# A change to a kernel

A Trainium2 kernel in raw Bass. Each change is traced through the code before it is run; then its result is given, and at the end why.

## The inputs

From the reference program:

~~~python
D_MODEL = 1024
BATCH = 1
SEQ = 128
DEPTH = 2
DEC_BATCH = 1
DEC_SEQ = 256
PAST_LEN = 128
GRID_W = 64
HA = 4
DHA = 64
A_W = HA * 2 * DHA
POOL_WINDOWS = (2, 4, 8, 16)
POOL_G = 4
POOL_GC = 128
POOL_W = POOL_G * POOL_GC
HC = 8
KVC = 2
REPC = HC // KVC
DHC = 64
WINDOW = 128
C_W = HC * DHC
N_BRANCH = 3
BRANCH_W = 512
QBLK = 128
SPLITS = (A_W, A_W, A_W, POOL_W, C_W, KVC * DHC, KVC * DHC)
IN_W = sum(SPLITS)
ROPE_BASE = 10000.0
ROT_HALF = 32
D_FF = 2816
N_EXP = 8
TOP_K = 2
D_FF_E = 1408
N_DENSE = (DEPTH + 1) // 2
N_MOE = DEPTH // 2
EPS = 1e-6
NEG_INF = -1e30
kernel_name = "hybrid_diffusion_prefix_step"
F32 = jnp.float32
_drawn_inputs = setup_inputs
def setup_inputs(seed: int = 0) -> dict:
    key = jax.random.key(seed)
    ks = iter(jax.random.split(key, 40))
    def nrm(shape, scale=1.0):
        return jax.random.normal(next(ks), shape, F32) * scale
    def gain(shape):
        return 1.0 + nrm(shape, 0.05)
    D = D_MODEL
    return {
        "x_prompt": nrm((BATCH, SEQ, D)),
        "x_sample": nrm((DEC_BATCH, DEC_SEQ, D)),
        "cache_diff_k": nrm((DEC_BATCH, DEPTH, PAST_LEN, HA, 2, DHA)),
        "cache_diff_v": nrm((DEC_BATCH, DEPTH, PAST_LEN, HA, 2 * DHA)),
        "cache_win_k": nrm((DEC_BATCH, DEPTH, PAST_LEN, KVC, DHC)),
        "cache_win_v": nrm((DEC_BATCH, DEPTH, PAST_LEN, KVC, DHC)),
        "c": nrm((DEC_BATCH, D)),
        "c_ctx": nrm((D,)),
        "w_ada": nrm((DEPTH, D, 6 * D), 0.5 * D ** -0.5),
        "b_ada": nrm((DEPTH, 6 * D), 0.01),
        "norm1_g": gain((DEPTH, D)),
        "norm2_g": gain((DEPTH, D)),
        "w_in": nrm((DEPTH, D, IN_W), D ** -0.5),
        "w_gate": nrm((DEPTH, D, N_BRANCH * D), D ** -0.5),
        "lam_p": nrm((DEPTH, 4, DHA), 0.1),
        "subln_g": gain((DEPTH, 2 * DHA)),
        "w_pool": nrm((DEPTH, POOL_G, POOL_GC, POOL_GC), POOL_GC ** -0.5),
        "pool_scale": gain((DEPTH, POOL_W)),
        "sink": nrm((DEPTH, HC), 0.5),
        "w_branch": nrm((DEPTH, N_BRANCH, BRANCH_W, D), BRANCH_W ** -0.5),
        "w_out": nrm((DEPTH, D, D), D ** -0.5),
        "w_ff_gate": nrm((N_DENSE, D, D_FF), D ** -0.5),
        "w_ff_up": nrm((N_DENSE, D, D_FF), D ** -0.5),
        "w_ff_down": nrm((N_DENSE, D_FF, D), D_FF ** -0.5),
        "w_router": nrm((N_MOE, D, N_EXP), D ** -0.5),
        "w_ex_gate": nrm((N_MOE, N_EXP, D, D_FF_E), D ** -0.5),
        "w_ex_up": nrm((N_MOE, N_EXP, D, D_FF_E), D ** -0.5),
        "w_ex_down": nrm((N_MOE, N_EXP, D_FF_E, D), D_FF_E ** -0.5),
        "final_g": gain((D,)),
    }
def setup_inputs(seed=0):
    import zlib
    import numpy as np
    out = dict(_drawn_inputs(seed))
    spreads = {}
    factors = {'cache_win_k': 3.122,
     'cache_win_v': 3.073,
     'b_ada': 2.898,
     'subln_g': 4.454,
     'pool_scale': 4.079,
     'sink': 22.681,
     'norm2_g': 2.674}
    for name, (base, spread) in spreads.items():
        noise = np.random.default_rng([zlib.crc32(name.encode()), seed]).standard_normal(out[name].shape)
        drawn = base * np.exp(spread * noise) if base else spread * noise
        out[name] = __import__('jax').numpy.asarray(drawn.astype(out[name].dtype))
    for name, factor in factors.items():
        out[name] = (out[name] * factor).astype(out[name].dtype)
    return out
~~~

## The kernel

This version passes the check below. Parts that the changes do not touch are left out, as marked.

~~~python
import math
from contextlib import ExitStack
import numpy as np
import concourse.bass as bass
from concourse import mybir
F32 = mybir.dt.float32
F32R = mybir.dt.float32r
ALU = mybir.AluOpType
ACT = mybir.ActivationFunctionType
X = mybir.AxisListType.X
P = 128
D = 1024
KD = D // P
DEPTH = 2
BLK = 3
T = BLK * P
# ... lines 17 to 61 left out
def shape_constants():
    ident = np.eye(P, dtype=np.float32)
# ... lines 64 to 89 left out
    before = (q[:, None] < q[None, :]).astype(np.float32)
    slots = np.broadcast_to(np.arange(P, dtype=np.float32), (P, P))
    token = (q[:, None] + P * np.arange(BLK)[None, :]).astype(np.float32)
    return np.concatenate([ident, mask.reshape(P, 256), rope.reshape(P, 128), tri.reshape(P, 64),
# ... lines 94 to 98 left out
def prefix_step_kernel(nc, a, outs, const):
    y_prompt, y_sample, new_dk, new_dv, new_wk, new_wv = outs
    ctx = ExitStack()
    with ctx:
# ... lines 103 to 111 left out
        def sem(name):
            return ctx.enter_context(nc.semaphore(name))
# ... lines 114 to 129 left out
        oraw = place("oraw", [4, T])
# ... lines 131 to 136 left out
        ones = place("ones", [P])
        epsc = place("epsc", [1])
# ... lines 139 to 147 left out
        subg = place("subg", [DEPTH])
# ... lines 149 to 176 left out
        osq = at("osq", 4 * T, gbuf_at, shape=[4, T])
# ... lines 178 to 218 left out
        rope_t = at("rope_t", 256, oraw_at, shape=[2, 128])
        assert top[0] <= sb_end, (top[0], sb_end)
        assert shared + 2 * KF * T * 4 + 6144 <= sb_end
        ident = cst[:, 0:P]
        mask = cst[:, C_MASK:C_ROPE].rearrange("p (i k) -> p i k", i=2)
        rope = cst[:, C_ROPE:C_TRI].rearrange("p (b c i) -> p b c i", b=2, c=2)
        tri = cst[:, C_TRI:C_POOL]
        ps = ctx.enter_context(nc.psum_tensor("ps", [P, 8, 512], F32))
        def pair(g):
            return ps[:, 2 * g:2 * g + 2, 0:T]
        raw_in = [sem(f"raw_in{j}") for j in range(RING)]
        hi_done, lo_done, mm_done = sem("hi_done"), sem("lo_done"), sem("mm_done")
        ada_row, ada_turned, ada_read = sem("ada_row"), sem("ada_turned"), sem("ada_read")
        early_in = [sem(f"early_in{j}") for j in range(EARLY)]
        x_in, const_in, mods_ready = sem("x_in"), sem("const_in"), sem("mods_ready")
        res_done, half_done, down_m = sem("res_done"), sem("half_done"), sem("down_m")
        rstd_ready, rms_bc = sem("rstd_ready"), sem("rms_bc")
        init_in, ones_set = sem("init_in"), sem("ones_set")
        x_tr, x_ev, v_tr, v_ev = sem("x_tr"), sem("x_ev"), sem("v_tr"), sem("v_ev")
        sil_zeroed, silc_ready, pick_ready = sem("sil_zeroed"), sem("silc_ready"), sem("pick_ready")
        sqs_done, mod_done = sem("sqs_done"), sem("mod_done")
        sq_done, ssq_done, xn_done, hf_done = sem("sq_done"), sem("ssq_done"), sem("xn_done"), sem("hf_done")
        h_ready = sem("h_ready")
        win_evac, rope_done, tr_done, tr_evac = sem("win_evac"), sem("rope_done"), sem("tr_done"), sem("tr_evac")
        layer_in = [sem(f"layer_in{l}") for l in range(DEPTH)]
        poolm_in, kv_out = sem("poolm_in"), sem("kv_out")
        pool_mm, pool_ev, pooly_mm = sem("pool_mm"), sem("pool_ev"), sem("pooly_mm")
# ... lines 246 to 251 stand in the diff
        rt_done, sel_ready = sem("rt_done"), sem("sel_ready")
        mraw_in = [sem(f"mraw_in{j}") for j in range(MRAW)]
        h2_tr, h2_ev, h2_out, slotc_in, pos_mm = sem("h2_tr"), sem("h2_ev"), sem("h2_out"), sem("slotc_in"), sem("pos_mm")
        x2_tr, x2_ev, rows_mm, rows_ev = sem("x2_tr"), sem("x2_ev"), sem("rows_mm"), sem("rows_ev")
        pos_ready, gat_ready, idx_mm, idx_ready = sem("pos_ready"), sem("gat_ready"), sem("idx_mm"), sem("idx_ready")
        xr_in, xg_tr, xgh_done, xg_ready = sem("xr_in"), sem("xg_tr"), sem("xgh_done"), sem("xg_ready")
        esil_done, val_done, ht_done, ehh_done = sem("esil_done"), sem("val_done"), sem("ht_done"), sem("ehh_done")
        ehid_done, ya_ev, yv_ev, yd_out = sem("ehid_done"), sem("ya_ev"), sem("yv_ev"), sem("yd_out")
        row_ready, ymin_in = sem("row_ready"), [sem(f"ymin_in{b}") for b in range(BLK)]
        ymax_in = [sem(f"ymax_in{b}") for b in range(BLK)]
        fin_x, fin_sq, fin_std, fin_y = sem("fin_x"), sem("fin_sq"), sem("fin_std"), sem("fin_y")
        sil_done, hid_done, unit_done = sem("sil_done"), sem("hid_done"), sem("unit_done")
        y_out = sem("y_out")
        h2d = nc.dram_tensor("h2d", [T, D], F32).ap()
        yd = nc.dram_tensor("yd", [MAX_TASKS * P, D], F32).ap()
        chain_v, chain_u, chain_m = sem("chain_v"), sem("chain_u"), sem("chain_m")
        rms_done, orms_done = sem("rms_done"), sem("orms_done")
        lam_done, lam_sums, chain_p = sem("lam_done"), sem("lam_sums"), sem("chain_p")
        rt_sub, rt_exp, wrout_in = sem("rt_sub"), sem("rt_exp"), sem("wrout_in")
        chain_s = sem("chain_s")
        pool_step, down_step = sem("pool_step"), sem("down_step")
        n_init = 5 + 3 + 2
        def gate_slot(l, o, half, j):
            return BASE[l] + N_WIN + 6 * o + 3 * half + j + sum(ADA_SLOTS[2 * l + 2:2 * l + 2 + min(o, 2)])
        def branch_slot(l, o, half):
            return gate_slot(l, o, half, 2)
        def out_slot(l, j):
            return gate_slot(l, 3, 0, 0) + j
        def ada_slot(phase, i):
# ... lines 281 to 284 left out
            l, kind = (phase - 2) // 2, (phase - 2) % 2
            return gate_slot(l, kind + 1, 0, 0) - ADA_SLOTS[phase] + i
# ... lines 287 to 312 left out
        def _(sp):
# ... lines 314 to 347 left out
            for l in range(DEPTH):
# ... lines 349 to 352 left out
                for o, br in enumerate(ORDER):
                    if o:
                        modulation(2 * l + o + 1)
                    for half in range(2):
                        for j in range(2):
                            k_by_cols(gate_slot(l, o, half, j), a["w_gate"][l], KD,
# ... lines 359 to 412 left out
        def _(pool):
            pool.memset(epsc[:, :], EPS)
            pool.memset(ones[:, :], 1.0).then_inc(ones_set, 1)
# ... lines 416 to 433 left out
            for half in range(2):
                pool.dma_start(yd.rearrange("(t p) d -> p t d", p=P)[:, :, 512 * half:512 * half + 512],
                               cst[:, 0:512].unsqueeze(1).to_broadcast([P, MAX_TASKS, 512])).then_inc(yd_out, 16)
# ... lines 437 to 473 left out
        def _(pe):
# ... lines 475 to 480 left out
            def ada_product(phase, i):
# ... lines 482 to 486 left out
                for k in range(KD):
                    j = k % 4
                    mm = pe.matmul(ps[32 * j:32 * j + 32, 7, 0:256], sil32[:, k, :], w[:, k, :], start=(k < 4), stop=(k >= 4),
                                   tile_position=(0, 32 * j))
# ... lines 491 to 499 left out
            def mean_squares(i):
                for part in range(3):
# ... lines 502 to 505 left out
                    for b in range(BLK):
                        t = slice(b * P, (b + 1) * P)
                        mm = pe.matmul(ps[:, 4 + b, 0:1], macc[:, 5 + part, t] if part else ssum[:, 0, t], ones[:, 0:1],
# ... lines 509 to 511 left out
                for b in range(BLK):
                    mm = pe.matmul(ps[:, 6, b * P:(b + 1) * P], rcol[:, 1, b:b + 1].to_broadcast([P, P]), ident, start=True,
                                   stop=True)
                mm.then_inc(rms_bc, 1)
            def rot_transposes(l, ti):
# ... lines 517 to 520 left out
                for c in range(2):
                    for b in range(BLK):
                        src = kcd[:, b, c * P:(c + 1) * P] if ti == 6 else stage[:, ti % 2, b, c * P:(c + 1) * P]
                        mm = pe.transpose(ps[:, 4 + c, b * P:(b + 1) * P], src, ident)
                mm.then_inc(tr_done, 1)
            def input_projection(l):
# ... lines 527 to 557 left out
                for c in range(6):
                    mm = pe.transpose(ps[:, 4 + c // 4, (c % 4) * P:(c % 4 + 1) * P], ctxk[:, c * P:(c + 1) * P], ident)
# ... lines 560 to 574 left out
            def attention(l, kind):
                st0 = 24 * l + 12 * kind
                it0 = 36 * l + 12 * kind
                per = 1 + kind
                phase = 2 + 2 * l + kind
                def scores(t):
# ... lines 581 to 584 left out
                    q, kk = (qTA, kTA[:, h, k0:k0 + nk]) if kind == 0 else (qTC, kTC[:, h // 2, k0:k0 + nk])
                    for m in range(2):
                        r = slice(64 * m, 64 * m + 64)
# ... lines 588 to 590 left out
                def transposes(i):
# ... lines 592 to 596 left out
                    for kb in range(1 if t % 3 == 0 else 3):
                        mm = pe.transpose(ps[:, 4 + (it0 + i) % 2, kb * P:(kb + 1) * P],
                                          ebuf[:, t % 2, m, kb * P:(kb + 1) * P], ident)
                    mm.then_inc(tp_done, 1)
                def values(i):
                    t, m = i // per, i % per
                    h, qb = t // 3, t % 3
                    pe.wait_ge(pt_evac, it0 + i + 1)
                    grp = 8 * l + 4 * kind + h
                    if qb == 0 and m == 0 and grp >= 1:
                        pe.wait_ge(o_evac, grp)
                    c = slice(h * P, (h + 1) * P) if kind == 0 else slice(512 + (h // 2) * 64, 576 + (h // 2) * 64)
                    keys = [vtok[:, 0, c]] if qb == 0 else [vtok[:, 1, c], vtok[:, 2, c], ctxv[:, c]]
                    rows = slice(0, P) if kind == 0 else slice(64 * m, 64 * m + 64)
                    for kb, v in enumerate(keys):
                        mm = pe.matmul(ps[rows, 6, qb * P:(qb + 1) * P], v,
                                       pt[:, (it0 + i) % 2, kb * P:(kb + 1) * P],
                                       start=(kb == 0), stop=(kb == len(keys) - 1))
                    mm.then_inc(pv_done, 1)
                pe.wait_ge(gate_evac, 12 * l + 4 * (kind + 1))
                scores(0)
                scores(1)
                pe.wait_ge(merge_done, 6 * l + 2 * (kind + 1))
                n = 12 * per
                for i in range(n):
                    if i % per == 0 and i // per + 2 < 12:
                        scores(i // per + 2)
                    if i % per == 0 and i // per < ADA_SLOTS[phase]:
                        ada_product(phase, i // per)
                    transposes(i)
                    if i >= 1:
# ... lines 628 to 642 stand in the diff
                        mm.then_inc(half_done, 1)
                mm.then_inc(mm_done, 1)
            def branch(l, o):
                for half in range(2):
                    i = 6 * l + 2 * o + half
                    for j in range(2):
                        n = gate_slot(l, o, half, j)
                        pe.wait_ge(lo_done, split_count(n + 1))
                        if i and j == 0:
                            pe.wait_ge(gate_evac, 2 * i)
                        if o and half == 0 and j == 0:
                            pe.wait_ge(e_done, 24 * l + 12 * o)
                        wide(l, n, slot(n, KD), (hhi, hlo))
                    n = branch_slot(l, o, half)
                    pe.wait_ge(lo_done, split_count(n + 1))
                    pe.wait_ge(o_ready, 3 * l + o + 1)
                    if o:
                        pe.wait_ge(ada_read, 2 * l + o + 2)
                    if half:
                        pe.wait_ge(merge_done, i)
                    w = slot(n, 4)
                    for q in range(4):
                        for k in range(4):
                            mm = mm3(ps[:, 4 + q, 0:T], [y[:, k, q * P:(q + 1) * P] for y in w],
                                     [y[:, k, :] for y in (ohi, olo)], k == 0, k == 3)
                    mm.then_inc(mm_done, 1)
            def out_projection(l):
                pe.wait_ge(merged_ready, 2 * l + 1)
# ... lines 671 to 689 left out
            def router():
# ... lines 691 to 698 left out
                for b in range(BLK):
                    for k in range(KD):
                        mm = pe.transpose(ps[:, 2 * b + k // 4, (k % 4) * P:(k % 4 + 1) * P],
                                          macc[:, k, b * P:(b + 1) * P], ident)
                    mm.then_inc(h2_tr, 1)
                for b in range(BLK):
                    pe.wait_ge(h2_ev, b + 1)
                    for k in range(KD):
                        mm = pe.transpose(ps[:, 2 * b + k // 4, (k % 4) * P:(k % 4 + 1) * P],
                                          xT[:, k, b * P:(b + 1) * P], ident)
# ... lines 709 to 711 left out
                for b in range(BLK):
                    for c in range(b):
                        pe.matmul(ps[:, 6, b * N_EXP:(b + 1) * N_EXP], ones[:, :], rsm[:, c, 0:8],
                                  start=(c == 0), stop=False)
                    pe.matmul(ps[:, 6, b * N_EXP:(b + 1) * N_EXP], slotc[:, 0:P], rsm[:, b, 0:8], start=(b == 0), stop=True)
                for b in range(BLK):
                    mm = pe.matmul(ps[:, 6, 24:32], ones[:, :], rsm[:, b, 0:8], start=(b == 0), stop=(b == BLK - 1))
                mm.then_inc(pos_mm, 1)
                for r in range(3):
                    pe.wait_ge(x2_ev, r + 1)
                    for k in range(KD):
                        col = mods[:, 1, G2 + k, r:r + 1] if r < 2 else cols[:, 0, R_FIN + k:R_FIN + k + 1]
                        mm = pe.matmul(ps[:, 2 * r + k // 4, (k % 4) * P:(k % 4 + 1) * P], col.to_broadcast([P, P]), ident,
# ... lines 725 to 732 left out
            def rows_turned(arrived):
                pe.wait_ge(xr_in, arrived)
                for k in range(KD):
                    mm = pe.transpose(ps[:, 2 + k // 4, (k % 4) * P:(k % 4 + 1) * P], xrow[:, k * P:(k + 1) * P], ident)
                mm.then_inc(xg_tr, 1)
            def hidden_turned(c, q):
                pe.wait_ge(val_done, q * 3 + (c + 4))
                pe.wait_ge(ehid_done, q * 3 + (c + 2))
                for i in range(CHUNKS[c] // P):
                    mm = pe.transpose(ps[:, 6 + c % 2, i * P:(i + 1) * P], evalu[:, i * P:(i + 1) * P], ident)
# ... lines 743 to 833 left out
            for l in range(DEPTH):
                n = R_END if l == 0 else R_C
                mm = pe.transpose(ps[:, 6, l * P:l * P + n], vrows[0:n, l, :], ident[0:n, 0:n])
            mm.then_inc(v_tr, 1)
            pe.wait_ge(x_in, 32)
            for b in range(BLK):
                for k in range(KD):
                    mm = pe.transpose(ps[:, 2 * b + k // 4, k % 4 * P:(k % 4 + 1) * P], xtok[:, b, k * P:(k + 1) * P], ident)
# ... lines 842 to 868 left out
        def _(act):
# ... lines 870 to 885 left out
            def ada_end(phase):
                act.wait_ge(ada_turned, phase + 1)
                ada_turned_copy(ADA_AT[phase + 1] - 1).then_inc(ada_read, 1)
            def square(m0, m1):
                act.activation(macc[:, m0:m1, :], xT[:, m0:m1, :], ACT.Square).then_inc(sq_done, 1)
            def root(i):
                act.wait_ge(ssq_done, i + 1)
                act.activation(rcol[:, 0, :], ps[:, 4:4 + BLK, 0], ACT.Sqrt, scale=1.0 / D, bias=epsc[:, 0:1]).then_inc(rms_done, 1)
            def modulate(i):
                l, which = i // 2, i % 2
                sh = (SH1, SH2)[which]
                for p in range(4):
                    act.wait_ge(xn_done, 4 * i + p + 1)
                    k = 2 * p
                    for v, t in ((0, slice(P, T)), (1, slice(0, P))):
                        act.activation(macc[:, k, t], macc[:, k, t], ACT.Identity,
                                       scale=amul[:, l, which, k, v:v + 1],
                                       bias=mods[:, l, sh + k, v:v + 1]).then_inc(chain_m, 1)
# ... lines 904 to 940 left out
            def turned_evac(l, ti):
                act.wait_ge(tr_done, N_TR * l + ti + 1)
                src = ps[:, 4:6, 0:T]
                if ti < 2:
                    act.activation(qTA[:, 2 * ti:2 * ti + 2, :], src, copy, scale=DHA ** -0.5).then_inc(tr_evac, 1)
                elif ti < 4:
                    act.activation(kTA[:, 2 * ti - 4:2 * ti - 2, 0:T], src, copy).then_inc(tr_evac, 1)
                elif ti < 6:
                    act.activation(qTC[:, 2 * ti - 8:2 * ti - 6, :], src, copy, scale=DHC ** -0.5).then_inc(tr_evac, 1)
# ... lines 950 to 955 left out
            def pooling(l):
# ... lines 957 to 959 left out
                for g in range(4):
                    x = act.activation(oraw[:, g, :], ps[:, 4 + g, 0:T], copy, scale=cols[:, l, R_PS + g:R_PS + g + 1])
                    x.then_inc(chain_p, 1)
                act.wait_ge(chain_p, 4 * (l + 1))
                act.activation(ohi[:, :, :], oraw[:, :, :], copy).then_inc(oh_done, 1)
            def attention(l, kind):
                st0, it0, per, phase = 24 * l + 12 * kind, 36 * l + 12 * kind, 1 + kind, 2 + 2 * l + kind
                def exps(t):
# ... lines 968 to 971 left out
                    for m in range(2):
                        x = act.activation(ebuf[:, p, m, 0:nk], ps[:, 2 * p + m, 0:nk], ACT.Exp,
                                           bias=small[:, p, m:m + 1], accum_out=small[:, p, 2 + m:3 + m])
                    if kind == 1:
# ... lines 976 to 982 left out
                    nk = P if (i // per) % 3 == 0 else T
                    act.activation(pt[:, n % 2, 0:nk], ps[:, 4 + n % 2, 0:nk], copy).then_inc(pt_evac, 1)
                def o_copy(h):
                    act.wait_ge(pv_done, it0 + 3 * per * (h + 1))
                    act.activation(oraw[:, h, :], ps[:, 6, 0:T], copy).then_inc(o_evac, 1)
                if kind == 0:
                    act.wait_ge(kv_out, 16 * 6 * (l + 1))
                    act.wait_ge(o_ready, 3 * l + 1)
                else:
                    act.wait_ge(o_ready, 3 * l + 2)
                exps(0)
                for t in range(12):
                    if t + 1 < 12:
                        exps(t + 1)
                    if t < ADA_SLOTS[phase] and kind == 0:
                        hi(ada_slot(phase, t) + 2)
                    for m in range(per):
                        pt_copy(per * t + m)
                    if t < ADA_SLOTS[phase]:
                        ada_evac(phase, t)
                    if t % 3 == 0 and t >= 3:
                        o_copy(t // 3 - 1)
                    if t < ADA_SLOTS[phase] and kind == 1:
                        hi(ada_slot(phase, t) + 2)
                o_copy(3)
                ada_end(phase)
                act.wait_ge(o_evac, 8 * l + 4 * kind + 4)
# ... lines 1010 to 1016 stand in the diff
            def gate_out(l, o, half, j):
                n = gate_slot(l, o, half, j)
                act.wait_ge(mm_done, n + 1)
                i = 6 * l + 2 * o + half
                if i:
                    act.wait_ge(merge_done, i)
                act.activation(gbuf[:, 2 * j:2 * j + 2, :], pair(n % 2), ACT.Tanh, scale=0.5).then_inc(gate_evac, 1)
            def units():
                n0 = UNITS_AT[0]
                with act.Fori(0, N_HALF) as u:
                    def unit_hi(s):
                        act.wait_ge(raw_in[s % RING], u * (32 * UNIT // RING) + 32 * raw_turn(n0 + s))
                        act.wait_ge(mm_done, u * UNIT + (n0 + s - RING + 1))
                        used = len(DOWN[s - GU]) * D if GU <= s < UNIT else SLOT
                        act.activation(whi[:, s % RING, 0:used], raw[:, s % RING, 0:used], copy).then_inc(hi_done, 1)
                    for s in range(UNIT):
                        unit_hi(s + 2)
                        if s < GU:
                            act.wait_ge(mm_done, u * UNIT + (n0 + s + 1))
                            if s >= 2:
                                act.wait_ge(hid_done, u * GU + (s - 1))
                            act.activation(sil[:, s % 2, :], ps[:, 2 * (s % 2), 0:T], ACT.Silu).then_inc(sil_done, 1)
                    for m0, m1 in ((0, 2), (2, 4), (4, 6), (6, 7), (7, 8)):
                        act.wait_ge(unit_done, u * 8 + (8 + m1))
                        square(m0, m1)
            def expert_hi(s, q):
                n0, m = UNITS_AT[1], s % E_UNIT
# ... lines 1044 to 1072 left out
            def experts():
# ... lines 1074 to 1078 left out
                act.activation(fin[:, 0, 0:1], epsc[:, :], copy).then_inc(ya_ev, 1)
# ... lines 1080 to 1085 left out
                act.activation(fin[:, 1, 0:1], epsc[:, :], ACT.Sqrt)
                for b in range(BLK):
# ... lines 1088 to 1090 left out
                    act.activation(fin[:, 1, b:b + 1], fin[:, 0, b:b + 1], ACT.Sqrt, scale=1.0 / D, bias=epsc[:, 0:1]
# ... lines 1092 to 1099 left out
            act.dma_start(lamrow[:, :, :].rearrange("p a b c -> p (a b c)"),
                          a["lam_p"].rearrange("(o l) r d -> o (l r d)", o=1).to_broadcast([P, DEPTH * 4 * DHA])
                          ).then_inc(init_in, 16)
            act.dma_start(sinkr[:, :, :].rearrange("p l h -> p (l h)"),
                          a["sink"].rearrange("(o l) h -> o (l h)", o=1).to_broadcast([P, DEPTH * HC])
# ... lines 1105 to 1124 left out
                    root(0)
            ada_end(0)
            hi(win_slot(0, 0))
            act.wait_ge(mods_ready, 1)
            for l in range(DEPTH):
                b0 = BASE[l]
                if l:
                    root(2 * l)
                modulate(2 * l)
                for s in range(N_WIN):
                    hi(win_slot(l, s + 2))
                    input_evac(l, s)
                    if s == 2:
                        turned_evac(l, 0)
                    if s >= 2 and s - 1 in STAGED:
                        turned_evac(l, STAGED.index(s - 1))
                    if l == 0 and s == 2:
                        ada_evac(1, 0)
                    if l == 0 and s == 3:
                        ada_end(1)
                turned_evac(l, 6)
                turned_evac(l, 7)
                pooling(l)
                for o in range(3):
                    if o:
                        attention(l, o - 1)
                    for half in range(2):
# ... lines 1152 to 1157 stand in the diff
                    k = slice(4 * half, 4 * half + 4)
                    act.wait_ge(mm_done, gate_slot(l, 2, 1, 1) + 1)
                    act.wait_ge(merge_done, 6 * l + 5 + half)
                    act.activation(hhi[:, k, :], macc[:, k, :], copy, scale=0.5).then_inc(mh_done, 1)
                for j in range(4):
                    if l == 1 and j >= 2:
                        expert_hi(j - 2, 0)
                    else:
                        hi(out_slot(l, j + 2))
                    if j:
                        act.wait_ge(res_done, 8 * l + 2 * j)
                        square(2 * j - 2, 2 * j)
                for m in (6, 7):
                    act.wait_ge(res_done, 8 * l + m + 1)
                    square(m, m + 1)
                root(2 * l + 1)
                modulate(2 * l + 1)
                if l == 0:
                    units()
                else:
                    for b in range(BLK):
                        act.wait_ge(h2_tr, b + 1)
                        act.activation(h2tok[:, b, :], ps[:, 2 * b:2 * b + 2, :].rearrange("p a c -> p (a c)"), copy
                                       ).then_inc(h2_ev, 1)
                    act.wait_ge(h2_ev, BLK)
                    act.dma_start(h2d.rearrange("(b p) d -> p b d", p=P), h2tok[:, :, :]).then_inc(h2_out, 16)
                    for b in range(BLK):
                        act.wait_ge(x2_tr, b + 1)
# ... lines 1186 to 1192 left out
        def _(dve):
            count = [0]
            def link(ins):
                count[0] += 1
                ins.then_inc(chain_v, 1)
                dve.wait_ge(chain_v, count[0])
# ... lines 1199 to 1211 left out
            def reciprocal_root(i):
                dve.wait_ge(rms_done, i + 1)
                dve.reciprocal(rcol[:, 1, :], rcol[:, 0, :]).then_inc(rstd_ready, 1)
            def scaled(i, p):
                dve.wait_ge(rms_bc, i + 1)
                ch = slice(2 * p, 2 * p + 2)
                dve.tensor_tensor(macc[:, ch, :], xT[:, ch, :], ps[:, 6, 0:T].unsqueeze(1).to_broadcast([P, 2, T]),
                                  ALU.mult).then_inc(xn_done, 1)
            def shifted(i, p):
                l, which, k = i // 2, i % 2, 2 * p + 1
                dve.wait_ge(xn_done, 4 * i + p + 1)
                for v, t in ((0, slice(P, T)), (1, slice(0, P))):
                    x = dve.tensor_scalar(macc[:, k, t], macc[:, k, t], amul[:, l, which, k, v:v + 1],
                                          mods[:, l, (SH1, SH2)[which] + k, v:v + 1], ALU.mult, ALU.add)
                x.then_inc(mod_done, 1)
            def h_low(i, p):
                k = slice(2 * p, 2 * p + 2)
                dve.wait_ge(hf_done, 4 * i + p + 1)
                dve.tensor_tensor(hlo[:, k, :], macc[:, k, :], hhi[:, k, :].bitcast(F32), ALU.subtract).then_inc(h_ready, 1)
            def normalise(i, scale=True):
                for p in range(4):
                    if scale:
# ... lines 1234 to 1241 left out
            def modulations(l, c0, c1, norms, read):
                dve.wait_ge(ada_read, read)
                b = cols[:, l, R_BADA + c0:R_BADA + c1].unsqueeze(2).to_broadcast([P, c1 - c0, 2])
                m = mods[:, l, c0:c1]
                link(dve.tensor_tensor(m, turned[:, l, c0:c1, :], b, ALU.add))
                for which in norms:
                    sc, g = ((SC1, R_N1), (SC2, R_N2))[which]
                    link(dve.tensor_scalar(amul[:, l, which], mods[:, l, sc:sc + KD, :], 1.0, None, ALU.add))
                    link(dve.tensor_tensor(amul[:, l, which], amul[:, l, which],
                                           cols[:, l, g:g + KD].unsqueeze(2).to_broadcast([P, KD, 2]), ALU.mult))
                if 0 in norms:
                    lam_init = 0.8 - 0.6 * math.exp(-0.3 * l)
                    link(dve.tensor_scalar(subg[:, l:l + 1], cols[:, l, R_SUB:R_SUB + 1], 1.0 - lam_init, None, ALU.mult))
            def rotate(l, ti):
# ... lines 1256 to 1258 left out
                for b in range(2):
                    x = stage[:, ti % 2, b + 1, 0:heads * 64].rearrange("p (h s f i) -> p h s f i", h=heads, s=2, f=2)
                    co, si = (rope[:, b, c, :].rearrange("p (s i) -> p s i", s=2).unsqueeze(1)
                              .to_broadcast([P, heads, 2, 16]) for c in range(2))
# ... lines 1263 to 1265 left out
                    dve.tensor_tensor(t1, a2, si, ALU.mult)
                    link(dve.tensor_tensor(t2, a1, si, ALU.mult))
                    dve.tensor_tensor(a1, a1, co, ALU.mult)
                    link(dve.tensor_tensor(a2, a2, co, ALU.mult))
# ... lines 1270 to 1283 left out
            def attention(l, kind):
                st0, phase = 24 * l + 12 * kind, 2 + 2 * l + kind
                def maxima(t):
                    p, nk = t % 2, (P if t % 3 == 0 else T)
                    dve.wait_ge(s_done, st0 + t + 1)
                    if kind == 1 and t % 3:
                        far = ps[:, 2 * p:2 * p + 2, (2 - t % 3) * P:(3 - t % 3) * P]
                        link(dve.tensor_tensor(far, far, mask[:, t % 3 - 1, :].unsqueeze(1).to_broadcast([P, 2, P]), ALU.add))
                    x = dve.tensor_reduce(small[:, p, 0:2], ps[:, 2 * p:2 * p + 2, 0:nk], X, ALU.max, negate=True)
                    if kind == 1:
                        hp = t // 3
                        link(x)
                        link(dve.tensor_tensor(small[:, p, 0:2], small[:, p, 0:2], nsink[:, l, 2 * hp:2 * hp + 2], ALU.min))
                        x = dve.tensor_tensor(small[:, p, 4:6], small[:, p, 0:2], sinkr[:, l, 2 * hp:2 * hp + 2], ALU.add)
                    x.then_inc(nmax_done, 1)
                def normal(t):
                    p, nk = t % 2, (P if t % 3 == 0 else T)
                    dve.wait_ge(e_done, st0 + t + 1)
                    e = [ebuf[:, p, m, 0:nk] for m in range(2)]
                    if kind == 1:
                        link(dve.tensor_tensor(small[:, p, 2:4], small[:, p, 2:4], small[:, p, 6:8], ALU.add))
                    link(dve.reciprocal(small[:, p, 8:10], small[:, p, 2:4]))
                    if kind == 0:
                        link(dve.tensor_scalar(small[:, p, 9:10], small[:, p, 9:10], neglam[:, l:l + 1], None, ALU.mult))
                        link(dve.tensor_scalar(e[0], e[0], small[:, p, 8:9], None, ALU.mult))
                        dve.scalar_tensor_tensor(e[0], e[1], small[:, p, 9:10], e[0], ALU.mult, ALU.add).then_inc(p_done, 1)
                    else:
                        dve.tensor_scalar(e[0], e[0], small[:, p, 8:9], None, ALU.mult)
                        dve.tensor_scalar(e[1], e[1], small[:, p, 9:10], None, ALU.mult).then_inc(p_done, 1)
                maxima(0)
                for t in range(12):
                    if t + 1 < 12:
                        maxima(t + 1)
                    normal(t)
                    if 0 < t < ADA_SLOTS[phase]:
                        lo(ada_slot(phase, t) + 1)
                    if t == ADA_SLOTS[phase] - 1:
# ... lines 1321 to 1331 stand in the diff
            def merge(l, o, half):
                dve.wait_ge(mm_done, branch_slot(l, o, half) + 1)
                dve.wait_ge(gate_evac, 12 * l + 4 * o + 2 * half + 2)
                dst = macc[:, 4 * half:4 * half + 4, :]
                if o == 0:
                    dve.scalar_tensor_tensor(dst, gbuf[:, :, :], 1.0, ps[:, 4:8, 0:T], ALU.add, ALU.mult).then_inc(merge_done, 1)
                else:
                    link(dve.scalar_tensor_tensor(gbuf[:, :, :], gbuf[:, :, :], 1.0, ps[:, 4:8, 0:T], ALU.add, ALU.mult))
                    dve.tensor_tensor(dst, dst, gbuf[:, :, :], ALU.add).then_inc(merge_done, 1)
            def merged_low(l, half):
                k = slice(4 * half, 4 * half + 4)
                dve.wait_ge(mh_done, 2 * l + half + 1)
                dve.scalar_tensor_tensor(hlo[:, k, :], macc[:, k, :], 0.5, hhi[:, k, :].bitcast(F32), ALU.mult, ALU.subtract
                                         ).then_inc(merged_ready, 1)
            def residual(l, n, j):
                for c in range(2):
                    m = 2 * j + c
                    if c:
                        dve.wait_ge(mm_done, n + 1)
                    else:
                        dve.wait_ge(half_done, 4 * l + j + 1)
                    for v, t in ((0, slice(P, T)), (1, slice(0, P))):
                        x = dve.scalar_tensor_tensor(xT[:, m, t], ps[:, 2 * (n % 2) + c, t], mods[:, l, G1 + m, v:v + 1],
                                                     xT[:, m, t], ALU.mult, ALU.add)
                    x.then_inc(res_done, 1)
            def router():
                dve.wait_ge(rt_done, 1)
                lg, ex, sel = rsm[:, :, 8:16], rsm[:, :, 8:16], rsm[:, :, 0:8]
                link(dve.tensor_copy(lg, ps[:, 6, 0:BLK * 8].rearrange("p (b e) -> p b e", b=BLK)))
                mx = small[:, 0, 0:BLK]
                for b in range(BLK):
                    mine = lg[:, b, :].unsqueeze(2).to_broadcast([P, 8, 8])
                    other = lg[:, b, :].unsqueeze(1).to_broadcast([P, 8, 8])
# ... lines 1365 to 1368 left out
                    link(dve.tensor_tensor(eq, eq, tri.rearrange("p (e j) -> p e j", e=8), ALU.mult))
# ... lines 1370 to 1373 left out
                dve.tensor_tensor(lg, lg, mx.unsqueeze(2).to_broadcast([P, BLK, 8]), ALU.subtract).then_inc(rt_sub, 1)
# ... lines 1375 to 1380 left out
                link(dve.tensor_tensor(square8, tri.rearrange("p (e j) -> p e j", e=8),
                                       count.unsqueeze(1).to_broadcast([P, 8, 8]), ALU.mult))
                link(dve.tensor_reduce(first, square8, X, ALU.add))
                link(dve.tensor_tensor(behind, first, count, ALU.add))
                index = slotc[:, P:P + NQ].unsqueeze(2).to_broadcast([P, NQ, 8])
                begun = by_task[:, 0]
                dve.tensor_tensor(begun, first.unsqueeze(1).to_broadcast([P, NQ, 8]), index, ALU.is_gt)
                link(dve.tensor_tensor(owner[:, :, :], behind.unsqueeze(1).to_broadcast([P, NQ, 8]), index, ALU.is_gt))
                link(dve.tensor_tensor(owner[:, :, :], owner[:, :, :], begun, ALU.subtract))
                base = tk[:, 4, :]
                dve.tensor_tensor(by_task[:, 0], owner[:, :, :], slotc[:, P:P + 8].unsqueeze(1).to_broadcast([P, NQ, 8]), ALU.mult)
                link(dve.tensor_tensor(by_task[:, 1], owner[:, :, :], first.unsqueeze(1).to_broadcast([P, NQ, 8]), ALU.mult))
# ... lines 1393 to 1395 left out
                link(dve.tensor_scalar(base, base, float(P), 1.0, ALU.mult, ALU.add))
# ... lines 1397 to 1400 left out
                link(dve.scalar_tensor_tensor(posx[:, :, :], pos, 1.0, sel, ALU.add, ALU.mult))
                for b in range(BLK):
                    x = dve.tensor_tensor(by_task[:, b], owner[:, :, :], posx[:, b, :].unsqueeze(1).to_broadcast([P, NQ, 8]),
                                          ALU.mult)
                link(x)
                link(dve.tensor_reduce(posq[:, :, :], by_task[:, :, :, :], X, ALU.add))
                link(dve.tensor_tensor(posq[:, :, :], posq[:, :, :], base.unsqueeze(1).to_broadcast([P, BLK, NQ]),
# ... lines 1408 to 1414 left out
                link(dve.tensor_tensor(g8, ex, sel, ALU.mult))
                link(dve.tensor_reduce(mx, g8, X, ALU.add))
                link(dve.reciprocal(mx, mx))
                link(dve.tensor_tensor(g8, g8, mx.unsqueeze(2).to_broadcast([P, BLK, 8]), ALU.mult))
                row, other = rowx[:, 0], rowx[:, 1]
                link(dve.tensor_scalar(tk[:, 4, 0:8], first, float(P), None, ALU.mult))
                link(dve.tensor_tensor(row, sel, tk[:, 4, 0:8].unsqueeze(1).to_broadcast([P, BLK, 8]), ALU.mult))
# ... lines 1422 to 1425 left out
                link(dve.tensor_tensor(other, row, rowf[:, 1, :].unsqueeze(2).to_broadcast([P, BLK, 8]), ALU.is_equal))
                link(dve.tensor_tensor(other, other, g8, ALU.mult))
# ... lines 1428 to 1451 left out
            def expert_task(q, more):
                n0 = UNITS_AT[1]
                for s in range(E_UNIT):
                    if more or s + 2 < E_UNIT:
                        expert_lo(s + 2, q)
                    if s in (4, 8, 12):
# ... lines 1458 to 1460 left out
                        dve.tensor_tensor(evalu[:, 0:CHUNKS[c]], esil[:, 0:CHUNKS[c]], ps[:, 2 * (c % 2) + 1, 0:CHUNKS[c]],
                                          ALU.mult).then_inc(val_done, 1)
                    if s in (5, 9, 14):
                        c = (s - 5) // 4
                        dve.wait_ge(ehh_done, q * 3 + (c + 1))
                        k = slice(4 * c, 4 * c + CHUNKS[c] // P)
# ... lines 1467 to 1478 left out
            def experts():
# ... lines 1480 to 1485 left out
                def weighed(y, r, b):
                    link(dve.scalar_tensor_tensor(y[:, b, :], y[:, b, :], wrow[:, r, b:b + 1], rows[:, 1 if b == 0 else 0, :],
                                                  ALU.mult, ALU.mult))
                    return dve.tensor_tensor(xtok2[:, b, :], xtok2[:, b, :], y[:, b, :], ALU.add)
                def scaled(b):
                    dve.wait_ge(fin_std, b + 1)
                    link(dve.reciprocal(fin[:, 1, b:b + 1], fin[:, 1, b:b + 1]))
                    dve.scalar_tensor_tensor(xtok2[:, b, :], xtok2[:, b, :], fin[:, 1, b:b + 1], rows[:, 2, :],
                                             ALU.mult, ALU.mult).then_inc(fin_y, 1)
# ... lines 1495 to 1503 left out
            def units():
                n0 = UNITS_AT[0]
                with dve.Fori(0, N_HALF) as u:
# ... lines 1507 to 1511 left out
                    for s in range(UNIT):
                        unit_lo(s + 2)
                        if s < GU:
                            dve.wait_ge(sil_done, u * GU + (s + 1))
                            dve.tensor_tensor(val[:, s % 2, :], sil[:, s % 2, :], ps[:, 2 * (s % 2) + 1, 0:T], ALU.mult
# ... lines 1517 to 1522 left out
                    for m in range(KD):
# ... lines 1524 to 1527 left out
                        for v, t in ((0, slice(P, T)), (1, slice(0, P))):
                            x = dve.scalar_tensor_tensor(xT[:, m, t], ps[:, m, t], mods[:, 0, G2 + m, v:v + 1], xT[:, m, t],
                                                         ALU.mult, ALU.add)
# ... lines 1531 to 1544 left out
            dve.tensor_reduce(pick[:, :], ident.rearrange("p (j v) -> p v j", v=32)[:, 0:2, :], X, ALU.add).then_inc(pick_ready, 1)
            link(dve.tensor_tensor(lamprod[:, :, :], lamrow[:, :, 0, :], lamrow[:, :, 1, :], ALU.mult))
            link(dve.tensor_reduce(lamp[:, :, :].rearrange("p l i -> p (l i)"), lamprod[:, :, :], X, ALU.add))
            dve.tensor_scalar(nsink[:, :, :], sinkr[:, :, :], -1.0, None, ALU.mult).then_inc(lam_sums, 1)
            dve.wait_ge(v_ev, 3)
            link(dve.tensor_tensor(neglam[:, :], lamp[:, :, 1], lamp[:, :, 0], ALU.subtract))
            for l in range(DEPTH):
                dve.tensor_scalar(neglam[:, l:l + 1], neglam[:, l:l + 1], -(0.8 - 0.6 * math.exp(-0.3 * l)), None,
                                  ALU.add).then_inc(lam_done, 1)
            dve.wait_ge(lam_done, DEPTH)
            first_sum(SQ0[0])
            second_sum(SQ0[0])
            reciprocal_root(0)
            for p in range(4):
                scaled(0, p)
            modulations(0, 0, 2 * KD, (0,), 1)
            dve.memset(small[:, 0, 0:1], 0.0).then_inc(mods_ready, 1)
            lo(win_slot(0, 0))
            for l in range(DEPTH):
                b0 = BASE[l]
                if l:
                    reciprocal_root(2 * l)
                normalise(2 * l, l > 0)
                for s in range(N_WIN):
                    lo(win_slot(l, s + 2))
                    if s in STAGED:
                        rotate(l, STAGED.index(s))
                o_low(l, 0)
# ... lines 1573 to 1582 stand in the diff
                            merged_low(l, 0)
                        merge(l, o, half)
                merged_low(l, 1)
                for j in range(4):
                    if l == 1 and j >= 2:
                        expert_lo(j - 2, 0)
                    else:
                        lo(out_slot(l, j + 2))
                    if j == 2:
                        first_sum(SQ0[2 * l + 1])
                    if j == 3:
                        second_sum(SQ0[2 * l + 1])
                    residual(l, out_slot(l, j), j)
                reciprocal_root(2 * l + 1)
                normalise(2 * l + 1)
                if l == 0:
                    modulations(1, 0, 2 * KD, (0,), 4)
                if l == 0:
                    units()
                else:
                    router()
                    experts()
_INS = ["x_prompt", "x_sample", "cache_diff_k", "cache_diff_v", "cache_win_k", "cache_win_v", "c", "c_ctx",
        "w_ada", "b_ada", "norm1_g", "norm2_g", "w_in", "w_gate", "lam_p", "subln_g", "w_pool", "pool_scale",
        "sink", "w_branch", "w_out", "w_ff_gate", "w_ff_up", "w_ff_down", "w_router", "w_ex_gate", "w_ex_up",
        "w_ex_down", "final_g"]
_OUTS = [(1, 128, 1024), (1, 256, 1024), (1, 2, 128, 4, 2, 64), (1, 2, 128, 4, 128), (1, 2, 128, 2, 64),
         (1, 2, 128, 2, 64)]
def kernel(**inputs):
# ... lines 1612 to 1615 left out
    for name in _INS:
        x = np.ascontiguousarray(inputs[name])
        arrays[f"in_{name}_dram"] = x
        args[name] = nc.dram_tensor(f"in_{name}_dram", x.shape, mybir.dt.from_np(x.dtype), kind="ExternalInput").ap()
    const = shape_constants()
    arrays["shape_constants_dram"] = const
    cap = nc.dram_tensor("shape_constants_dram", const.shape, F32, kind="ExternalInput").ap()
    outs = [nc.dram_tensor(f"out_{i}_dram", s, F32, kind="ExternalOutput").ap() for i, s in enumerate(_OUTS)]
# ... lines 1624 to 1626 left out
~~~

## The check

Each version is built for the chip and then run in the instruction-level simulator with its race detector on. The run must end, and the outputs must be finite and agree with the reference within bounds. A version can fail by a data race, a semaphore race, a deadlock, NaN or inf, wrong values, a read of memory that it has not written, or a refusal by the build. The simulator fills memory that was never written with NaN and refuses most reads of bytes that still belong to an earlier tile.

## Change 1, to the kernel above

~~~diff
--- before.py
+++ after.py
@@ -246,6 +246,7 @@
         s_done, nmax_done, e_done, p_done = sem("s_done"), sem("nmax_done"), sem("e_done"), sem("p_done")
         tp_done, pt_evac, pv_done, o_evac = sem("tp_done"), sem("pt_evac"), sem("pv_done"), sem("o_evac")
         osq_done, oss_done, on_done = sem("osq_done"), sem("oss_done"), sem("on_done")
+        orec_done, ospread_done = sem("orec_done"), sem("ospread_done")
         oh_done, o_ready = sem("oh_done"), sem("o_ready")
         gate_evac, merge_done = sem("gate_evac"), sem("merge_done")
         mh_done, merged_ready = sem("mh_done"), sem("merged_ready")
@@ -628,15 +629,27 @@
                         values(i - 1)
                 values(n - 1)
                 ada_end(phase)
-                if kind == 0:
-                    pe.wait_ge(osq_done, l + 1)
-                    pe.wait_ge(ada_read, phase + 1)
-                    for h in range(4):
-                        mm = pe.matmul(ps[:, 4 + h, 0:T], ones[:, :], osq[:, h, :], start=True, stop=True)
-                    mm.then_inc(oss_done, 1)
+            def head_squares(l):
+                pe.wait_ge(osq_done, l + 1)
+                for h in range(4):
+                    g = slice(32 * h, 32 * h + 32)
+                    mm = pe.matmul(ps[g, 4, 0:T], ones[:, 0:32], osq[:, h, :], start=True, stop=True,
+                                   tile_position=(0, 32 * h))
+                mm.then_inc(oss_done, 1)
+            def head_roots(l):
+                pe.wait_ge(orec_done, l + 1)
+                pe.wait_ge(ada_read, 2 * l + 3)
+                for h in range(4):
+                    mm = pe.matmul(ps[:, 4 + h, 0:T], ident[:, 32 * h:32 * h + 1].to_broadcast([P, P]), osq[:, 3, :],
+                                   start=True, stop=True)
+                mm.then_inc(ospread_done, 1)
             def wide(l, n, w, x):
                 for j in range(2):
                     for k in range(KD):
+                        if n == gate_slot(l, 1, 0, 0) and (j, k) == (0, 6):
+                            head_squares(l)
+                        if n == gate_slot(l, 1, 0, 1) and (j, k) == (0, 1):
+                            head_roots(l)
                         mm = mm3(ps[:, 2 * (n % 2) + j, 0:T], [y[:, k, j * P:(j + 1) * P] for y in w],
                                  [y[:, k, :] for y in x], k == 0, k == KD - 1)
                     if j == 0 and n >= out_slot(l, 0):
@@ -1010,7 +1023,11 @@
                 if kind == 0:
                     act.activation(osq[:, :, :], oraw[:, :, :], ACT.Square).then_inc(osq_done, 1)
                     act.wait_ge(oss_done, l + 1)
-                    act.activation(osq[:, :, :], ps[:, 4:8, 0:T], ACT.Sqrt, scale=1.0 / P, bias=epsc[:, 0:1]).then_inc(orms_done, 1)
+                    act.activation(osq[:, 3, :], ps[:, 4, 0:T], ACT.Sqrt, scale=1.0 / P, bias=epsc[:, 0:1]).then_inc(orms_done, 1)
+                else:
+                    o_high(l, kind)
+            def o_high(l, kind):
+                if kind == 0:
                     act.wait_ge(on_done, l + 1)
                 act.wait_ge(mm_done, branch_slot(l, kind, 1) + 1)
                 act.activation(ohi[:, :, :], oraw[:, :, :], copy).then_inc(oh_done, 1)
@@ -1152,6 +1169,8 @@
                         for j in range(2):
                             n = gate_slot(l, o, half, j)
                             hi(n + 2)
+                            if (o, half, j) == (1, 0, 1):
+                                o_high(l, 0)
                             gate_out(l, o, half, j)
                         hi(branch_slot(l, o, half) + 2)
                 for half in range(2):
@@ -1321,11 +1340,11 @@
                         lo(ada_slot(phase, t) + 2)
                 if kind == 0:
                     dve.wait_ge(orms_done, l + 1)
-                    link(dve.reciprocal(osq[:, :, :], osq[:, :, :]))
-                    dve.scalar_tensor_tensor(oraw[:, :, :].rearrange("p a b -> p (a b)"),
-                                             oraw[:, :, :].rearrange("p a b -> p (a b)"), subg[:, l:l + 1],
-                                             osq[:, :, :].rearrange("p a b -> p (a b)"), ALU.mult, ALU.mult
-                                             ).then_inc(on_done, 1)
+                    dve.reciprocal(osq[:, 3, :], osq[:, 3, :]).then_inc(orec_done, 1)
+            def heads_scaled(l):
+                dve.wait_ge(ospread_done, l + 1)
+                dve.scalar_tensor_tensor(oraw[:, :, :], oraw[:, :, :], subg[:, l:l + 1], ps[:, 4:8, 0:T], ALU.mult, ALU.mult
+                                         ).then_inc(on_done, 1)
             def o_low(l, o):
                 dve.wait_ge(oh_done, 3 * l + o + 1)
                 dve.tensor_tensor(olo[:, :, :], oraw[:, :, :], ohi[:, :, :].bitcast(F32), ALU.subtract).then_inc(o_ready, 1)
@@ -1573,10 +1592,13 @@
                 for o in range(3):
                     if o:
                         attention(l, o - 1)
+                    if o == 2:
                         o_low(l, o)
                     for half in range(2):
                         for j in range(2):
                             lo(gate_slot(l, o, half, j) + 2)
+                            if o == 1 and half == 0:
+                                (heads_scaled, lambda l: o_low(l, 1))[j](l)
                         lo(branch_slot(l, o, half) + 2)
                         if o == 2 and half == 1:
                             modulations(l, 2 * KD, N_ADA, (1,), 4 + 2 * l)
~~~

### Trace

**Step 1. Hunks in order.**
- Semaphore hunk: adds `orec_done` and `ospread_done`.
- PE hunk: removes the kind-0 tail of `attention`. Adds `head_squares` (bank 4, four column tiles, `oss_done`) and `head_roots` (banks 4 to 7, `ospread_done`). `wide` calls them at (j,k)=(0,6) of slot g=`gate_slot(l,1,0,0)` and at (0,1) of slot g+1.
- ACT hunk: the Sqrt shrinks to `osq[:, 3, :]` from bank 4. The `ohi` copy moves into `o_high`.
- ACT loop: `o_high(l, 0)` runs between `hi` and `gate_out` of (1,0,1).
- DVE hunk: the reciprocal shrinks to `osq[:, 3, :]`. `heads_scaled` reads banks 4:8 and writes `oraw`.
- DVE loop: `o_low(l,1)` moves into the gate loop after `lo`.

**Step 2. Values.** For h=0..3, `ones[:, 0:32]` is K=128, M=32. The output `ps[32h:32h+32, 4, 0:384]` therefore holds, in each of its 32 rows, the column sums of squares of head h. 384 fp32 is 1536 bytes, inside one bank. All 128 partitions are written, so `ps[:, 4, 0:T]` has no unwritten row for the Sqrt. Sqrt with `scale=1.0 / P` and then the reciprocal gives the inverse rms of head h in rows 32h..32h+31 of `osq[:, 3, :]`. In `head_roots`, lhsT[k,m] = ident[k,32h], so out[m,t] = osq[32h,3,t]. That is head h's root on every partition, in bank 4+h. `heads_scaled` pairs `oraw[:, h, :]` with bank 4+h. The product oraw·subg·root is what the removed lines formed.

**Step 3. Are the operands legal?** The column tiles start at 0, 32, 64 and 96, matching `tile_position=(0, 32 * h)`, the form `ada_product` uses. The Trainium skill's PSUM page says a `first_mm` clears bits only over the bank and the quadrants written. Four starts in one bank at four quadrants do not disturb each other, and none accumulates. The tiles are column tiles of one row tile, which may share a bank. `heads_scaled` has one PSUM tensor input, `oraw` in SBUF and a [P,1] scalar, with shapes [128,4,384] on all three tensors. The stride-0 lhsT has the form of the `rcol` broadcast in `mean_squares`.

**Step 4. Does the insertion break the open group of `wide`?** Slot g accumulates in bank 2*(g%2), one of 0 to 3. The insertions write banks 4 to 7, so no bit of the open group is cleared. `mm` in the helpers is local to them, and `wide` reassigns its own immediately afterwards, so `half_done` and `mm_done` keep their instruction.

**Step 5. Is bank 4 free at `head_squares`?** Its last readers are the `pt_copy` activations. `values(i)` waits `pt_evac` for every i, `o_copy(3)` waits `pv_done`, and the Square follows `act.wait_ge(o_evac, 8 * l + 4 * kind + 4)`. `osq_done` l+1 therefore covers those reads. The dropped `ada_read` wait concerned the ada bank 7, which this function does not touch. The internals of `ada_end` on PE are left out, but ACT's `ada_end` copy stands ahead of the Square in ACT's strict FIFO.

**Step 6. Are banks 4 to 7 free at `head_roots`?** Bank 4: the Sqrt's read completes before `orms_done`, then comes `orec_done`. Bank 5: same `pt_evac` argument. Bank 6: `o_evac` preceded `osq_done`. Bank 7: `pe.wait_ge(ada_read, 2 * l + 3)`, and phase is 2+2l, so this equals the removed `phase + 1`. For l=0 it is 3 and for l=1 it is 5.

**Step 7. Are banks 4 to 7 read before the branch overwrites them?** `branch` half 0 waits `o_ready` 3l+2. That comes from `o_low(l,1)`, which waits `oh_done` 3l+2 from `o_high`, which waits `on_done` from `heads_scaled`. Bank reads finish first. Meanwhile PE writes slot g+1 in banks 0 to 3 only, and ACT's `gate_out` reads there too.

**Step 8. `osq` lies on `gbuf`. Does a gate write land on live data?** `osq = at("osq", 4 * T, gbuf_at, ...)`. `gate_out(l,1,0,0)` writes gbuf[0:2], on `osq` heads 0 and 1. Their only reader is `head_squares`, issued before the end of slot g, and `mm_done` g+1 is waited. Matmuls complete in program order per the TensorE page. `gate_out(l,1,0,1)` writes gbuf[2:4], on top of the live `osq[:, 3, :]`. It stands behind `o_high(l,0)`, which waits `on_done`, hence `ospread_done` on the last reader and `orec_done` on the writer. The Sqrt overwriting `osq[:, 3]` waits `oss_done` on the h=3 matmul, so that closes as well.

**Step 9. `oraw`.** The Square reads it before `osq_done`; `heads_scaled` writes it at the end of the chain oss, orms, orec, ospread. `o_high` reads after `on_done`. `o_low` on the same DVE reads after `oh_done`, which implies completion of the write. The kind-1 `o_copy` overwrites after `act.wait_ge(o_ready, 3 * l + 2)`. `ohi` is free by the `branch_slot(l, 0, 1) + 1` wait.

**Step 10. Can the queues lock?** PE at slot g needs `lo` of g. ACT's `hi(ada_slot(phase, t) + 2)` at the last t gives g-1+2 = g+1, and DVE's loop has `lo(ada_slot(phase, t) + 2)` at t = ADA-1, also g+1. Both precede the oss/orms waits. So slots g and g+1 are ready before ACT blocks on `oss_done`. PE runs g up to (0,6), needs `osq_done` only, and posts `oss_done`. ACT Sqrt, then DVE reciprocal post `orec_done`. PE finishes g; ACT does `hi(g+2)` and gate_out(g). DVE `lo(g+2)` needs that `hi`, which is ahead of ACT's wait. PE at g+1 (0,1) has `orec_done` and posts `ospread_done`, DVE runs `heads_scaled`, ACT, past `hi(g+3)`, passes `on_done`. DVE's `lo(g+3)` needs `hi(g+3)`, issued before `o_high`. Any ring wait inside `hi` or `lo` (bodies left out) could ask at most for slots PE can finish without `o_high`: g+1 needs only `orec_done`. Had `o_high` stood before `hi(g+3)` the order would still hold; no cycle appears.

**Step 11. Counts.** `oh_done`: pooling 3l+1, `o_high(l,0)` 3l+2, `o_high(l,1)` 3l+3; `o_low` waits 3l+o+1 for o=0,1,2. `orec_done`, `ospread_done`, `oss_done`, `orms_done`, `on_done` rise once per layer, waited at l+1. The tuple `(heads_scaled, lambda l: o_low(l, 1))[j](l)` runs the first at j=0 and the second at j=1, only at o=1, half=0. For o=2, `o_low` stays after attention and `o_high(l,1)` is called by the else arm. Each semaphore has one incrementing engine.

**Step 12. Weighing.** No fault found. The riskiest access is the live `osq[:, 3, :]` under `gbuf[:, 2:4]`; it is closed by `act.wait_ge(on_done, l + 1)` in `o_high`, placed before `gate_out(l,1,0,1)`. The unseen ring waits and ada copies leave a small doubt. The forecast is a pass.

Verdict before the run: it passes the check (chance of passing: 91 in 100).

### Result

The version passed the check. It also gave the right result on a Trainium2 chip.

## Why change 1 passed

A near version failed with a data race:

~~~text
RaceCondition: Single-core race (core 0)
WRITE(gbuf_59) without proper synchronization with prior op READ(osq_103) which is PE instruction #1530, but this WRITE is only synchronized with PE instructions through #1524.
Prior Instruction I-2783 :  PE Matmult out=[dt.float32@ps_set+3072:[[4096, 128], [1, 384]]] in=[dt.float32@osq_103_set:[[1536, 128], [1, 384]], dt.float32@cst_64_set+64:[[576, 128], [0, 128]]] start_tensor_calc=True stop_tensor_calc=True tile_size=(128, 128) tile_position=(0, 0) 
[cut]
~~~

From that version to this one:

~~~diff
--- before.py
+++ after.py
@@ -641,5 +641,5 @@
                 pe.wait_ge(ada_read, 2 * l + 3)
                 for h in range(4):
-                    mm = pe.matmul(ps[:, 4 + h, 0:T], ident[:, 32 * h:32 * h + 1].to_broadcast([P, P]), osq[:, 0, :],
+                    mm = pe.matmul(ps[:, 4 + h, 0:T], ident[:, 32 * h:32 * h + 1].to_broadcast([P, P]), osq[:, 3, :],
                                    start=True, stop=True)
                 mm.then_inc(ospread_done, 1)
@@ -1024,5 +1024,5 @@
                     act.activation(osq[:, :, :], oraw[:, :, :], ACT.Square).then_inc(osq_done, 1)
                     act.wait_ge(oss_done, l + 1)
-                    act.activation(osq[:, 0, :], ps[:, 4, 0:T], ACT.Sqrt, scale=1.0 / P, bias=epsc[:, 0:1]).then_inc(orms_done, 1)
+                    act.activation(osq[:, 3, :], ps[:, 4, 0:T], ACT.Sqrt, scale=1.0 / P, bias=epsc[:, 0:1]).then_inc(orms_done, 1)
                 else:
                     o_high(l, kind)
@@ -1341,5 +1341,5 @@
                 if kind == 0:
                     dve.wait_ge(orms_done, l + 1)
-                    dve.reciprocal(osq[:, 0, :], osq[:, 0, :]).then_inc(orec_done, 1)
+                    dve.reciprocal(osq[:, 3, :], osq[:, 3, :]).then_inc(orec_done, 1)
             def heads_scaled(l):
                 dve.wait_ge(ospread_done, l + 1)
~~~

`osq` is placed at `gbuf_at`, so a gate write lands on it. `gate_out(l, 1, 0, 0)` writes `gbuf[:, 0:2]` once `mm_done` covers slot g = `gate_slot(l, 1, 0, 0)`. `head_roots` runs later, inside slot g+1, so nothing in that wait covers its reads. They are safe because they read `osq[:, 3, :]`. The write that covers row 3, `gate_out(l, 1, 0, 1)`, stands behind `o_high(l, 0)` and its `act.wait_ge(on_done, l + 1)`; it also waits for `mm_done` of slot g+1.

The near version kept the roots in `osq[:, 0, :]`. Its message names the matmul with output `ps_set+3072` (6 × 512, bank 6) and `cst_64_set+64` (32 × 2), the h = 2 matmul of `head_roots`, reading `osq_103_set` with no offset. PE order was known only through #1524, the read is #1530. The WRITE to `gbuf_59` is not named further; it is likely `gate_out(l, 1, 0, 0)`, which ACT issues before `o_high`.

The deciding rule, that one engine's write must be synchronized with another engine's earlier reads of the bytes it covers, comes from the message; the overlay and the waits come from the code. The near version's behaviour on a chip was not run.

The trace in hindsight. Step 8 decided it: it split the overlay by row, gave rows 0 and 1 only `head_squares` as reader, and put the write over row 3 behind `on_done`. Recounted, both hold, and the near version breaks exactly the first. Step 5 rested partly on the left-out body of PE's `ada_end`, and step 10 on the left-out bodies of `hi` and `lo`; the passing simulator run settles that no deadlock occurs there.

To carry over. When a value is moved within a buffer that is laid over another, list for each row its last reader and the first write by the other name, and check that the writer waits for that reader, not merely for an earlier slot's semaphore.
